# A change to a kernel

A Trainium2 kernel in raw Bass. Each change is traced through the code before it is run; then its result is given, and at the end why.

## The inputs

From the reference program:

~~~python
D_MODEL = 1024
BATCH = 1
SEQ = 256
DEPTH = 1
GRID_W = 64
CTX_LEN = 256
N_BRANCH = 3
BRANCH_WIDTH = D_MODEL // 2
POOL_WINDOWS = (2, 4, 8, 16)
POOL_GROUPS = len(POOL_WINDOWS)
POOL_GROUP_DIM = BRANCH_WIDTH // POOL_GROUPS
DIFF_HEAD_DIM = 64
DIFF_HEADS = BRANCH_WIDTH // (2 * DIFF_HEAD_DIM)
DIFF_V_DIM = 2 * DIFF_HEAD_DIM
DIFF_QK_WIDTH = DIFF_HEADS * 2 * DIFF_HEAD_DIM
DIFF_V_WIDTH = DIFF_HEADS * DIFF_V_DIM
ROPE_AXIS_FREQS = DIFF_HEAD_DIM // 4
ROPE_THETA = 10000.0
Q_BLOCK = 128
RWKV_HEAD = 64
RWKV_HEADS = BRANCH_WIDTH // RWKV_HEAD
RWKV_WIDTH = RWKV_HEADS * RWKV_HEAD
DECAY_LORA = 64
AAA_LORA = 64
GATE_LORA = 128
RWKV_SPLITS = (RWKV_WIDTH, RWKV_WIDTH, RWKV_WIDTH, 2 * DECAY_LORA, 2 * AAA_LORA, GATE_LORA)
RWKV_IN = 3 * RWKV_WIDTH + 2 * DECAY_LORA + 2 * AAA_LORA + GATE_LORA
IN_SPLITS = (BRANCH_WIDTH, DIFF_QK_WIDTH, DIFF_QK_WIDTH, DIFF_V_WIDTH, RWKV_IN, N_BRANCH * D_MODEL)
N_GROUPS = 4
EXPERTS_PER_GROUP = 8
TOP_K = 2
N_MOD = 6
def setup_inputs(seed=0):
    out = dict(first_inputs(seed))
    for name, value in second_inputs(seed + 1).items():
        if name != "x":
            out[name + "_2"] = value
    return out
def setup_inputs(seed=0):
    import zlib
    import numpy as np
    out = dict(_drawn_inputs(seed))
    spreads = {}
    factors = {'norm1_g': 2.801,
     'pool_scale': 2.903,
     'q_norm_g': 6.383,
     'k_norm_g': 5.819,
     'lambda_qk': 8.0,
     'subln_g': 4.424,
     'decay_w2': 4.473,
     'aaa_a2': 3.102,
     'k_k': 3.183,
     'gn_w': 6.814,
     'gn_b': 7.977,
     'mla_q_norm_2': 8.0,
     'mla_kv_norm_2': 8.0,
     'na_rel_bias_2': 28.394,
     'swa_sinks_2': 56.404}
    for name, (base, spread) in spreads.items():
        noise = np.random.default_rng([zlib.crc32(name.encode()), seed]).standard_normal(out[name].shape)
        drawn = base * np.exp(spread * noise) if base else spread * noise
        out[name] = jnp.asarray(drawn.astype(out[name].dtype))
    for name, factor in factors.items():
        out[name] = (out[name] * factor).astype(out[name].dtype)
    return out
~~~

## The kernel

This version passes the check below. Parts that the changes do not touch are left out, as marked.

~~~python
import math
from contextlib import ExitStack
import numpy as np
import concourse.bass as bass
from concourse import mybir
F32 = mybir.dt.float32
U32 = mybir.dt.uint32
I32 = mybir.dt.int32
ALU = mybir.AluOpType
ACT = mybir.ActivationFunctionType
AX = mybir.AxisListType.X
P = 128
D = 1024
KD = D // P
SEQ = 256
CTX = 256
T = CTX + SEQ
LAT = slice(CTX, T)
# ... lines 19 to 63 left out
def constants():
# ... lines 65 to 70 left out
    c["cos64"], c["sin64"], c["perm64"] = _rope(32, 64)
# ... lines 72 to 77 left out
        before = a < b if d == 0 else a > b
        upto = a <= b if d == 0 else a >= b
        after = a > b if d == 0 else a < b
# ... lines 81 to 91 left out
    c["swa"] = np.concatenate([seen, far[:P], seen, far[P:]], 1)
    c["number"] = np.arange(P, dtype=np.float32)[:, None]
    cnt = []
    for w in POOL_WINDOWS:
        lo = np.clip(np.arange(SEQ) - w // 2, 0, SEQ - 1)
        hi = np.clip(np.arange(SEQ) + w // 2 - 1, 0, SEQ - 1)
        cnt.append(1.0 / (hi - lo + 1))
# ... lines 99 to 106 left out
LATE = ("cnt", "swa")
# ... lines 108 to 126 left out
DOWN = [range(lo, min(lo + 4, FH)) for lo in range(0, FH, 4)]
# ... lines 128 to 151 left out
class Side:
# ... lines 153 to 158 left out
        self.base, self.it, self.step = {}, None, {}
    def at(self, key, value):
        if self.it is None or key not in self.step:
# ... lines 162 to 175 left out
    def does(self, ins):
        ins.then_inc(self.chain, 1)
        self.n_chain += 1
        self.eng.wait_ge(self.chain, self.at("chain_" + self.name, self.n_chain))
# ... lines 180 to 184 left out
def build(nc, dram, out):
    with ExitStack() as ctx:
# ... lines 187 to 189 left out
        def S(name):
            if name not in sems:
                sems[name] = ctx.enter_context(nc.semaphore(name))
            return sems[name]
        ring = sb("ring", RING * TILE)
# ... lines 195 to 205 left out
        small = sb("small", 180)
        item_expert = sb("item_expert", SPARE + 1, I32)
        idx = sb("idx", 32, U32)
        eps_c = sb("eps_c", 3)
        lane_start = sb("lane_start", COLS, I32)
        tots = At[:, KD * T:KD * T + SLOTS].rearrange("p (x c) -> p x c", x=8)
        MX, LM, GNC = 148, 80, 96
        neglam = small[:, LM + 4:LM + 5]
        c0t = small[:, 128:143]
        oneka = small[:, 144:148]
        negsink = small[:, 64:80]
        strips = small[:, GNC:GNC + 32]
        banks = [ctx.enter_context(nc.psum_tensor(f"bank{i}", [P, 512], F32)) for i in range(8)]
        H = Ht[:, :].rearrange("p (k t) -> p k t", k=KD)
        A = At[:, 0:KD * T].rearrange("p (k t) -> p k t", k=KD)
        def C(name):
            o, w = CONST_AT[name]
            return con[:, o:o + w]
# ... lines 224 to 226 left out
        def region(base, cols, pattern=None, **kw):
            v = arena[:, base:base + cols]
            return v.rearrange(pattern, **kw) if pattern else v
        slots_x = [ring[:, i * TILE:(i + 1) * TILE] if i < RING else region(EXTRA + (i - RING) * TILE, TILE)
                   for i in range(BODY)]
        id2 = C("eye64")
        ident, ones, blk = C("ident"), C("ones"), C("blk")
# ... lines 234 to 254 left out
        merged = [A[:, k, 0:CTX] for k in (5, 6, 7, 4)] + [sw[:, 1536 + 256 * i:1792 + 256 * i] for i in range(2)] + [
# ... lines 256 to 280 left out
        dch = small[:, 0:64].rearrange("p (x c) -> p x c", x=8)
        g_out = A[:, 0:4, 0:CTX]
# ... lines 283 to 297 left out
        def decay_of(h, step):
            c = chunks(step)
            at = small[h, c[0]:c[0] + 1]
# ... lines 301 to 326 left out
        before, item_row = region(4936, NE), region(4968, SPARE + 1)
# ... lines 328 to 354 left out
        osb = A
# ... lines 356 to 369 left out
        oq = region(0, 2048, "p (j t) -> p j t", j=8)
        okk = region(2048, 512)
# ... lines 372 to 382 left out
        rtmp = region(ATT2, 256)
        cnt_c, swa_c = region(16640, 1024), region(5120, 2 * T)
        def keys_at(x):
            lo, hi = (512 * (x - 1), 4096 + 512 * (x - 1)) if x else (19456, 19968)
            at = region(lo, 1)
            return [bass.AP(at.tensor, at.offset + CH * z, [at.ap[0], (hi - lo, 2), (2 * CH, NCH // 2), (1, CH)]) for z in range(2)]
        def rate_and_key(x):
            return keys_at(x) if x < 4 else keys_at(x)[::-1]
        def key_pair(x, c):
            lo, hi = (512 * (x - 1), 4096 + 512 * (x - 1)) if x else (19456, 19968)
            return region((lo if c < NCH // 2 else hi) + 2 * CH * (c % (NCH // 2)), 2 * CH)
        marks = {}
        def work(u, base):
            at = lambda o: [region(base + o + 512 * i, 512) for i in range(2)]
            return dict(p=at(1024 * (u % 3)), t=at(3072 + 1024 * (u % 2)),
                        nm=small[:, MX + 8 * (u % 4):MX + 8 * (u % 4) + 2],
                        den=small[:, MX + 8 * (u % 4) + 2:MX + 8 * (u % 4) + 4],
                        inv=small[:, MX + 8 * (u % 4) + 4:MX + 8 * (u % 4) + 6],
                        aux=small[:, MX + 8 * (u % 4) + 6:MX + 8 * (u % 4) + 8])
        def pair(u, base, qk, nk, pv, to, bias=None, sink=None, comb=False, need=()):
            return dict(work(u, base), qk=qk, nk=nk, pv=pv, out=to, bias=bias, sink=sink, comb=comb, need=need)
# ... lines 404 to 431 left out
        def swa_pairs():
            out = []
            for j in range(8):
                for qt in range(2):
                    qs = slice(qt * P, (qt + 1) * P)
                    band = swa_c[:, qt * T:(qt + 1) * T].rearrange("p (s t) -> p s t", s=2)
                    out.append(pair(len(out), ATT2, [(oq[r, j, qs], okk[r, :]) for r in HALF], T,
                                    [lambda x, g=g: ov[:, x, g * 64:(g + 1) * 64] for g in range(2)],
                                    oo[:, j, qs], bias=[band, band], need=(("band_in", 16),), sink=j))
            return out
        scored = {}
        block = ctx.enter_context(nc.Block())
        def barrier(side, name, k):
            me = side if isinstance(side, str) else side.name
            eng = {"pe": nc.tensor, "act": nc.scalar, "dve": nc.vector}[me]
            if me != "pe":
                if side.n_back:
                    eng.wait_ge(side.back, side.n_back)
                if side.n_chain:
                    eng.wait_ge(side.chain, side.n_chain)
            eng.nop().then_inc(S(f"{me}_at_phase"), 1)
            for other in ("pe", "act", "dve"):
                if other != me:
                    eng.wait_ge(S(f"{other}_at_phase"), k)
        @block.tensor
        def _(pe):
            st = {"n": 0, "rr": 0, "unit": 0, "loop": None, "banks": 8, "full": full, "back": back, "ring": ring_full, "free": tile_free}
# ... lines 459 to 461 left out
            def at(key, v):
                if st["loop"] is None:
# ... lines 464 to 466 left out
            def job(reader, own=False):
                b = 7 if own else st["rr"] % st["banks"]
                st["rr"] += not own
                if last_user[b] is not None:
# ... lines 471 to 473 left out
            def done(j, last):
                b, reader = j
                last.then_inc(st["full"], 1)
                st["n"] += 1
                gave[reader] += 1
                last_user[b] = (reader, gave[reader])
                reads[reader].append((banks[b], st["n"]))
            def drained(*who):
                for w in who or ("act", "dve"):
                    if gave[w]:
                        pe.wait_ge(st["back"][w], at("back_" + w, gave[w]))
            def unit(n=1):
# ... lines 486 to 489 left out
                    pe.wait_ge(st["ring"][t % len(st["ring"])], at("tile", 16 * (t // len(st["ring"]) + 1)))
                st["unit"] += n
                if o + n == UPT:
                    st["free"].append(st["n"] + 1)
                if st["ring"] is ring_x:
# ... lines 495 to 497 left out
            def mm(o, l, r, start, stop, **kw):
                return nc.tensor.matmul(o, l, r, start=start, stop=stop, **kw)
            def phase(k):
                if st["n"]:
                    pe.wait_ge(full, st["n"])
                barrier("pe", "", k)
# ... lines 504 to 537 left out
            def norm(name, sq, cols, halves=False, between=None, each=None):
# ... lines 539 to 551 left out
                for k in range(KD):
# ... lines 553 to 556 left out
                    if each is not None:
                        each(k)
                if between is not None:
# ... lines 560 to 577 left out
            def project(m_tiles, cols, reader, normed=None):
                n = cols.stop - cols.start
                for m in range(m_tiles):
                    j = job(reader)
                    for k in range(KD):
                        if normed and m == 0:
                            normed_in(normed, k, True, True)
                        last = mm(banks[j[0]][:, 0:n], unit(), A[:, k, cols], k == 0, k == KD - 1)
                    done(j, last)
            def pair_tile(m):
                w = unit(UPT)
                st["free"][-1] = st["n"] + 4
                block = lambda i, h, k: w[:, (8 * i + 4 * h + k) * P:(8 * i + 4 * h + k + 1) * P]
                first, second = slice(0, CTX), slice(CTX, T)
                x11, x21, x22, t3 = (lambda k, h=h, c=c: A[:, 4 * h + k, c] for h, c in
# ... lines 593 to 620 left out
            def project_tok(reader, src=A, between=lambda i: None):
                w = [unit(4) for _ in range(KD)]
                st["free"][-2] = st["free"][-1] = st["n"] + 4
# ... lines 624 to 629 left out
            def attention(name, pairs, between=lambda u: None):
                n = len(pairs)
                turned = {}
                scored[name] = []
                for u in range(n + 3):
                    if u < n:
                        it = pairs[u]
                        js = [job("act"), job("act")]
                        last = [None, None]
                        for c in range(0, it["nk"], SEQ):
                            for x in range(2):
                                l, r = it["qk"][x]
                                last[x] = mm(banks[js[x][0]][:, c:c + SEQ], l, r[:, c:c + SEQ], True, True)
                        for x in range(2):
                            done(js[x], last[x])
                        scored[name].append(([reads["act"][-2], reads["act"][-1]], gave["act"]))
                    if 0 <= u - 2 < n:
                        it = pairs[u - 2]
                        for x in range(len(it["pv"])):
                            pe.wait_ge(S("prob_" + name), len(it["pv"]) * (u - 2) + x + 1)
                            j = job("act")
                            for c in range(it["nk"] // P):
                                last = nc.tensor.transpose(banks[j[0]][:, c * P:(c + 1) * P],
                                                           it["p"][x][:, c * P:(c + 1) * P], ident)
                            done(j, last)
                        turned[u - 2] = gave["act"]
                    if 0 <= u - 3 < n:
                        it = pairs[u - 3]
                        pe.wait_ge(back["act"], turned[u - 3])
                        j = job("dve")
                        nk = it["nk"] // P
                        rows = HALF if len(it["pv"]) == 2 else (slice(0, P),)
                        for c in range(nk):
                            for x in range(len(it["pv"])):
                                last = mm(banks[j[0]][rows[x], 0:P], it["pv"][x](c), it["t"][x][:, c * P:(c + 1) * P],
                                          c == 0, c == nk - 1)
                        done(j, last)
                    between(u)
# ... lines 668 to 684 left out
            def ffn_down(n, name):
                q = n // 2
                marks["down_" + name] = []
                x11, x21, t3, x22 = (lambda k, lo=lo, c=c: hid[:, lo + k, c * q:(c + 1) * q]
                                     for lo, c in ((0, 0), (FH, 0), (0, 1), (FH, 1)))
                t1, t2, t4 = (lambda k, z=z: z[:, k, :] for z in hsums[n])
                tile = FT
                for m in range(KD // 2):
                    js = [None] * 7
                    for part, ks in enumerate(DOWN):
                        w = unit(UPT)
                        final = part == len(DOWN) - 1
                        if final:
                            st["free"][-1] = st["n"] + 7
# ... lines 699 to 722 left out
            def ffn(n, name, normed):
                marks[name] = dict(gave)
                marks["tile_" + name] = st["unit"] // UPT
                for f in range(FT):
                    w = unit(UPT)
                    st["free"][-1] = st["n"] + 4
# ... lines 729 to 731 left out
                    x11, x21, x22 = (lambda k, h=h, c=c: A[:, 4 * h + k, c] for h, c in
# ... lines 733 to 735 left out
                    def product(o, l, r, k_normed=None):
                        for k in range(4):
                            if f == 0 and k_normed is not None:
# ... lines 739 to 779 left out
            project(4, LAT, "act", "n1")
            project(4, LAT, "act")
# ... lines 782 to 795 left out
            def rwkv_tile(m):
                if m < NRW:
                    project(1, LAT if m < RW_K or m == RW_G else slice(0, T), "dve")
                else:
                    for k in range(KD):
                        unit()
                    st["free"][-1] = st["n"]
            for x in range(8):
# ... lines 804 to 813 left out
                src = q_in[:, x, :] if x < 4 else k_in[:, x - 4, LAT]
                j = job("dve")
                last = mm(banks[j[0]][:, 0:SEQ], C("perm64"), src, True, True)
# ... lines 817 to 829 left out
            attention("diff", diff_pairs(), second_slab)
# ... lines 831 to 856 left out
            def gated(m, n):
                j = job("act")
                for k in range(KD):
                    last = mm(banks[j[0]][:, 0:SEQ], unit(), A[:, k, LAT], k == 0, k == KD - 1)
# ... lines 861 to 870 left out
            for what, of in BEHIND:
                if what == "mods":
                    for g in of:
                        modulation(g)
                else:
                    for m in of:
# ... lines 877 to 880 left out
            phase(1)
# ... lines 882 to 1061 left out
            norm("n2", sq_m, LAT, between=second_context)
            js = [job("dve"), job("dve")]
            for k in range(KD):
                normed_in("n2", k, False, True)
                for i in range(2):
                    last = mm(banks[js[i][0]][:, 0:36], A[:, k, CTX + i * P:CTX + (i + 1) * P],
# ... lines 1068 to 1070 left out
            for half in range(2):
                for i in range(2):
                    j = job("act")
                    for k in range(4):
                        last = nc.tensor.transpose(banks[j[0]][:, k * P:(k + 1) * P],
                                                   A[:, 4 * half + k, CTX + i * P:CTX + (i + 1) * P], ident)
# ... lines 1077 to 1081 left out
            mm(b[:, 0:32], C("tri"), msk[:, 0, :], True, True)
            mm(b[:, 32:64], ones, msk[:, 0, :], True, False)
            mm(b[:, 32:64], C("tri"), msk[:, 1, :], False, True)
# ... lines 1085 to 1133 left out
            mm(b[0:NE, 32:33], C("tri")[0:NE, 0:NE], lcol[0:NE, 0:1], True, True)
            mm(b[0:NE, 33:34], C("tri")[0:NE, 0:NE], lcol[0:NE, 1:2], True, True)
            last = mm(b[:, 34:35], ones[0:NE, :], lcol[0:NE, 1:2], True, True)
            done(j, last)
            normal = {x: st[x] for x in ("unit", "ring", "free")}
            st.update(unit=0, ring=ring_x, free=free_first)
# ... lines 1140 to 1168 left out
            mm(b[0:1, 4 * n:5 * n], C("number")[0:NE, :], in_item[0:NE, :], True, True)
# ... lines 1170 to 1178 left out
            drained()
# ... lines 1180 to 1182 left out
            st.update(n=PER["n"], unit=BODY * UPT, rr=0, full=full_x, back=back_x, ring=ring_x, free=free_x)
# ... lines 1184 to 1186 left out
            with nc.tensor.Fori(0, n_rounds) as it:
                st["loop"] = (it, {"back_act": PER["act"], "back_dve": PER["dve"], "tile": 16})
                marks["expert"] = dict(gave)
                drained("act")
# ... lines 1191 to 1199 left out
                turned = gave["act"]
# ... lines 1201 to 1203 left out
                pe.wait_ge(st["back"]["act"], at("back_act", turned))
# ... lines 1205 to 1215 left out
            drained("dve")
# ... lines 1217 to 1230 left out
            for half in range(2):
                for g in range(4):
                    k = 2 * g + half
                    last = mm(banks[j[0]][32 * g:32 * g + 32, :], w[k][:, 0:32], A[:, k, :], half == 0, half == 1)
            done(j, last)
            def latent_sums(i):
                if i == 1:
                    pe.wait_ge(back["dve"], marks["proj2"]["dve"] + 5)
                    j = job("dve")
                    last = mm(banks[j[0]][:, 0:SEQ], C("perm32"), krt[:, LAT], True, True)
# ... lines 1241 to 1259 left out
            st["free"][-2] = st["free"][-1] = st["n"]
# ... lines 1261 to 1280 left out
            for g in range(4):
                j = job("dve")
                last = mm(banks[j[0]][64:96, :], C("perm32")[64:96, 64:96], qf[64:96, 2 * g:2 * g + 2, LAT], True, True)
# ... lines 1284 to 1290 left out
            phase(2)
            attention("even", even_pairs())
            phase(3)
            out_proj(lambda k: osb[:, k, :], T, "res_n4")
            norm("n4", sq_b, slice(0, T))
            ffn(T, "f0", "n4")
            norm("n5", A, slice(0, T))
            marks["proj3"] = dict(gave)
            copied = []
            def turned(x):
                pe.wait_ge(back["act"], copied[x])
                j = job("dve")
                last = mm(banks[j[0]][:, 0:SEQ], C("perm64"), okk[:, LAT] if x == 8 else oq[:, x, :], True, True)
                done(j, last)
            for x in range(9):
                project(1, slice(0, T) if x == 8 else LAT, "act", "n5" if x == 0 else None)
                copied.append(gave["act"])
                if x > 1:
# ... lines 1309 to 1326 stand in the diff
            ffn(SEQ, "f1", "n6")
            assert st["unit"] == N_TILES * UPT, (st["unit"] / UPT, N_TILES)
        @block.scalar
        def _(act):
            a = act_s
            f = nc.scalar.activation
            act.nop().then_inc(back_x["act"], PER["act"])
            act.dma_start(par[:, :], dram["par"]).then_inc(S("params_in"), 16)
            act.dma_start(con[:, 0:2 * P], dram["con"][:, 0:2 * P]).then_inc(S("params_in"), 16)
            act.dma_start(arena[:, ATT:ATT + 4096], dram["xin"]).then_inc(S("x_in"), 16)
            act.wait_ge(S("params_in"), 32)
            def norm(name, sq, cols, after=None, halves=False, pairs=None):
                n = cols.stop - cols.start
                f(small[:, LM + 6:LM + 7], eps_c[:, 0:1], ACT.Sqrt)
                if halves:
                    a.signals(f(sq[:, :, 0:CTX], H[:, :, 0:CTX], ACT.Square), "context_squared")
                for k in range(KD):
                    if halves:
                        act.wait_ge(back["dve"], marks[after]["dve"] + k // 2 + 1)
                        a.signals(f(sq[:, k, LAT], H[:, k, LAT], ACT.Square), "squared_" + name)
# ... lines 1347 to 1353 left out
                a.gives(f(rs_t[:, 0:n // 4], b[:, 0:n // 4], ACT.Sqrt, bias=eps_c[:, 0:1], scale=1.0 / D))
            def modulate(name, cols, shift):
                late = name == "n1"
                for k in range(KD):
# ... lines 1358 to 1365 left out
                    sc = coef[:, 2 * k:2 * k + 1] if shift is not None else Q("final_norm", k)
                    bias = shift[:, 2 * k:2 * k + 1] if shift is not None else 0.0
                    a.signals(f(A[:, k, LAT], A[:, k, LAT], ACT.Identity, bias=bias, scale=sc), "normed_" + name)
                for k in range(KD) if late else ():
                    c = 2 * k + 1
                    a.signals(f(A[:, k, 0:CTX], A[:, k, 0:CTX], ACT.Identity, bias=shift[:, c:c + 1],
                                scale=coef[:, c:c + 1]), "normed_ctx_" + name)
            def copies(n, dst, scale=1.0):
                for x in range(n):
                    b = a.take()
                    o = dst(x)
                    a.given(f(o, view(b, o), ACT.Copy, scale=scale))
            def view(b, o):
                n = o.free_size()
                v = b[:, 0:n]
                if len(o.shape) == 3:
                    v = v.rearrange("p (a b) -> p a b", b=o.shape[2])
                return v
            def attention(name, pairs, between=lambda u: None):
                n = len(pairs)
                for u in range(n + 2):
                    if u < n:
# ... lines 1388 to 1394 stand in the diff
                                      scale=1.0 if it["bias"] is None else -1.0, accum_out=it["den"][:, x:x + 1]))
                    if 0 <= u - 2 < n:
                        it = pairs[u - 2]
                        for x in range(len(it["pv"])):
                            b = a.take()
                            a.given(f(it["t"][x][:, 0:it["nk"]], b[:, 0:it["nk"]], ACT.Copy))
                    between(u)
            act.wait_ge(S("eps_set"), 1)
            c_of = lambda n: Q(n, 0, 16).rearrange("p (k x) -> p k x", x=2)
            a.signals(f(cond1[:, :, 0:2], c_of("c1"), ACT.Silu), "silu_c")
            f(Q("c2", 0, 16), Q("c2", 0, 16), ACT.Silu).then_inc(S("second_silu"), 1)
            def modulation(x):
                if x % KD == KD - 1:
                    b = a.take()
                    a.given(f(rs_t[:, :], b[:, :], ACT.Copy))
            copies(KD, lambda k: H[:, k, :])
# ... lines 1411 to 1419 left out
            copies(4, lambda j: pool_in[:, j, :])
            copies(4, lambda j: q_in[:, j, :])
            copies(4, lambda j: k_in[:, j, :])
            copies(4, lambda i: v_in[:, i, :])
            act.wait_ge(S("lam_dots"), 1)
            a.signals(f(small[:, LM + 2:LM + 4], small[:, LM:LM + 2], ACT.Exp), "lam_exp")
            for x in range(8):
# ... lines 1427 to 1433 left out
                a.gives(f(rs2[:, x % 2, 0:n], b[:, 0:n], ACT.Sqrt, bias=eps_c[:, 2:3] if x < 4 else eps_c[:, 0:1],
# ... lines 1435 to 1451 left out
            attention("diff", diff_pairs(), second_slab)
# ... lines 1453 to 1456 left out
            for h in range(4):
                b = a.take()
                a.given(f(dstd[:, h, :], b[:, 0:SEQ], ACT.Sqrt, bias=eps_c[:, 0:1], scale=1.0 / P))
# ... lines 1460 to 1475 left out
            def early(lo, hi):
                for i in range(lo, hi):
# ... lines 1478 to 1481 left out
            for x in range(8):
                act.wait_ge(S("cumulated"), x + 1)
                f(dch[:, x, :], tots[:, x, :], ACT.Exp, scale=LOG_DECAY)
                f(e1, cumt, ACT.Exp, scale=LOG_DECAY)
                f(e2, e4, ACT.Exp, scale=LOG_DECAY)
                a.signals(f(e3, cumt, ACT.Exp, scale=-LOG_DECAY), "exps")
                early(TAKEN[x], TAKEN[x + 1])
            barrier(a, "", 1)
            for step in range(NCH):
# ... lines 1491 to 1501 left out
                for level in range(4):
                    for hh in range(2):
                        b = a.take()[:, :].rearrange("p (j n) -> p j n", j=4)
                        lo = 0 if level < 3 else 64
                        a.given(f(SC[hh]["MA"][:, :, lo:128], b[:, :, lo:128], ACT.Copy))
# ... lines 1507 to 1525 left out
            a.signals(f(small[:, GNC:GNC + 16], small[:, GNC:GNC + 16], ACT.Sqrt, bias=eps_c[:, 1:2], scale=1.0 / 64),
# ... lines 1527 to 1532 left out
            norm("n2", sq_m, LAT, after="res_n2")
            modulate("n2", LAT, mod1[:, 48:64])
# ... lines 1535 to 1537 left out
            f(small[:, LM + 6:LM + 7], eps_c[:, 0:1], ACT.Exp)
            for half in range(2):
# ... lines 1540 to 1542 left out
                if half == 0:
                    act.wait_ge(S("group_max"), 1)
                    for i in range(2):
                        ins = f(r8[:, 180 + 4 * i:184 + 4 * i], logit[:, i, 0:4], ACT.Exp, bias=r8[:, 168 + i:169 + i],
# ... lines 1547 to 1549 left out
            f(r8[:, 174:176], r8[:, 172:174], ACT.Exp).then_inc(S("top_exp"), 1)
# ... lines 1551 to 1556 left out
            for k in range(0, DENSE, 2):
                b = a.take()
                a.given(f(A[:, k, :], b[:, :], ACT.Copy))
# ... lines 1560 to 1588 left out
            copies(1, lambda i: nav[:, i, :])
            for x in range(2):
                b = a.take()
                a.gives(f(mla_rk if x else rs_t[:, :], b[:, :], ACT.Sqrt, bias=eps_c[:, 0:1],
                          scale=1.0 / (256 if x == 0 else 128)))
            copies(3, lambda i: nav[:, 1 + i, :])
# ... lines 1595 to 1597 left out
            copies(1, lambda j: pair_first[0], 64 ** -0.5)
# ... lines 1599 to 1601 left out
            copies(1, lambda j: pair_first[1], 64 ** -0.5)
            copies(1, lambda j: pair_first[0])
# ... lines 1604 to 1606 left out
            copies(1, lambda j: pair_first[1])
            barrier(a, "", 2)
            act.dma_start(arena[:, 14336 + CTX:18432 + CTX], dram["nab"]).then_inc(S("bias_in"), 16)
            attention("even", even_pairs())
            barrier(a, "", 3)
            norm("n4", sq_b, slice(0, T), after="res_n4")
            modulate("n4", slice(0, T), mod2a[:, 48:64])
            def ffn(n, name):
                q = n // 2
                for m in range(FT):
                    z = fbufs[n][m % 2]
                    b = a.take()
                    a.given(f(z[:, 7, :], b[:, 0:q], ACT.Copy))
                    for half in range(2):
                        act.wait_ge(S("gate_summed_" + name), 2 * m + half + 1)
                        f(z[:, half, :], z[:, half, :], ACT.Silu).then_inc(S("gate_silu_" + name), 1)
            ffn(T, "f0")
            norm("n5", A, slice(0, T), pairs="f0")
            act.dma_start(swa_c, dram["swa"]).then_inc(S("band_in"), 16)
            act.dma_start(gains, dram["fin"]).then_inc(S("gains_in"), 16)
# ... lines 1627 to 1635 stand in the diff
            f(small[:, LM + 6:LM + 7], eps_c[:, 0:1], ACT.Sqrt)
            for m in range(KD // 2):
                b, n = marks["turned_out"][m]
                act.wait_ge(full, n)
                for i in range(2):
                    ins = f(A[:, 2 * m + i, LAT], b[:, i * SEQ:(i + 1) * SEQ], ACT.Square,
                            accum_out=token_sq[:, 4 * i + m:4 * i + m + 1])
                ins.then_inc(S("token_squares"), 1)
            act.wait_ge(S("token_sums"), 1)
            f(token_root, token_sum, ACT.Sqrt, bias=eps_c[:, 0:1], scale=1.0 / D).then_inc(S("token_roots"), 1)
            act.wait_ge(S("token_inverses"), 1)
            for i in range(2):
                f(res[:, i, 0:512].rearrange("p (m c) -> p m c", m=2), A[:, 4 * i:4 * i + 2, 0:CTX], ACT.Copy,
                  scale=token_inv[:, i:i + 1]).then_inc(S("scaled_out_act"), 1)
# ... lines 1650 to 1654 left out
        def _(dve):
# ... lines 1656 to 1658 left out
            ADD, SUB, MUL, MAX, EQ = ALU.add, ALU.subtract, ALU.mult, ALU.max, ALU.is_equal
            dve.nop().then_inc(back_x["dve"], PER["dve"])
            v.does(V.memset(small[:, :], 0.0))
            v.does(V.memset(cond1, 0.0))
            v.does(V.memset(eps_c[:, 0:1], EPS))
            v.does(V.memset(eps_c[:, 2:3], 64 * EPS))
            v.signals(V.memset(eps_c[:, 1:2], GN_EPS), "eps_set")
# ... lines 1666 to 1674 left out
            def norm(name, cols, m, part, g=None):
                n = cols.stop - cols.start
                late = name == "n1"
                def coefficients():
                    sc = m[:, 16 * part:16 * part + 16]
                    v.does(ts(coef[:, 0:16], sc, 1.0, None, ADD))
                    if g is not None:
                        cv = coef[:, 0:16].rearrange("p (k x) -> p k x", x=2)
                        v.does(tt(cv, cv, g.unsqueeze(2).broadcast_to((P, KD, 2)), MUL))
                if m is not None and not late:
# ... lines 1685 to 1689 left out
                if late:
                    for k in range(KD):
                        ins = tt(A[:, k, cols], H[:, k, cols], spread[:, 0:n], MUL)
# ... lines 1693 to 1696 left out
                    v.signals(V.memset(small[:, LM + 5:LM + 6], 0.0), "coef_n1")
                    for k in range(1, KD, 2):
                        ts(A[:, k, LAT], A[:, k, LAT], coef[:, 2 * k:2 * k + 1], m[:, 2 * k:2 * k + 1], MUL, ADD)\
                            .then_inc(S("normed_odd_n1"), 1)
                    return
                for k in range(KD + 1):
                    if k < KD:
                        ins = tt(A[:, k, cols], H[:, k, cols], spread[:, 0:n], MUL)
# ... lines 1705 to 1716 left out
                    z = A[:, y, 0:CTX] if both else A[:, y, LAT]
                    c = 2 * y + 1 if both else 2 * y
                    if m is None:
# ... lines 1720 to 1724 left out
            def attention(name, pairs, between=lambda u: None):
                n = len(pairs)
                for u in range(n + 4):
                    if 0 <= u - 4 < n:
                        it = pairs[u - 4]
                        b = v.take()
                        v.given(V.tensor_copy(it["out"], b[:, 0:P]))
                    between(u - 1)
                    if u < n:
                        it = pairs[u]
                        nk, nm = it["nk"], it["nm"]
                        of = lambda z: z.rearrange("p (g j) -> p j g", g=2)[:, it["sink"], :]
                        for sem, count in it["need"]:
                            dve.wait_ge(S(sem), count)
                        for x, (b, count) in enumerate(scored[name][u][0]):
                            dve.wait_ge(full, count)
                            if it["bias"] is None:
                                ins = V.tensor_reduce(nm[:, x:x + 1], b[:, 0:nk], AX, MAX, negate=True)
                            else:
                                scores = b[:, 0:nk].rearrange("p (s t) -> p s t", s=2)
                                first = 3e38 if it["sink"] is None else of(negsink)[:, x:x + 1]
# ... lines 1746 to 1756 stand in the diff
                        dve.wait_ge(back["act"], scored[name][u - 1][1])
                        if it["sink"] is not None:
                            v.does(tt(it["den"], it["den"], it["aux"], ADD))
                        v.does(V.reciprocal(inv, it["den"]))
                        if it["comb"]:
                            v.does(tt(inv[:, 1:2], inv[:, 1:2], neglam, MUL))
                            v.does(ts(p[1], p[1], inv[:, 1:2], None, MUL))
                            stt(out=p[0], in0=p[0], scalar=inv[:, 0:1], in1=p[1], op0=MUL, op1=ADD)\
                                .then_inc(S("prob_" + name), 1)
                        else:
                            for x in range(2):
                                ts(p[x][:, 0:nk], p[x][:, 0:nk], inv[:, x:x + 1], None, MUL)\
                                    .then_inc(S("prob_" + name), 1)
                dve.wait_ge(back["dve"], v.n_back)
            def rotate(dst, cos, sin, tmp, name=None, rows=slice(0, P)):
                b = v.take()[rows, 0:dst.free_size()]
                if len(dst.shape) == 3:
                    b = b.rearrange("p (h t) -> p h t", h=dst.shape[1])
                v.gives(tt(tmp, b, sin, MUL))
                v.does(tt(dst, dst, cos, MUL))
                ins = tt(dst, dst, tmp, ADD)
                v.signals(ins, name) if name else v.does(ins)
# ... lines 1779 to 1787 left out
            for g, w in enumerate(POOL_WINDOWS):
                dve.wait_ge(back["act"], marks["proj1"]["act"] + g + 1)
                v.does(V.tensor_copy(pads[0][:, 16:272], pool_in[:, g, :]))
                src, half, lo, hi = pads[0], 1, 1, 287
# ... lines 1792 to 1803 left out
                v.signals(tt(w1a[:, g, :], w1a[:, g, :], pool_in[:, g, :], SUB), "pool_diff")
# ... lines 1805 to 1808 left out
            for x in range(2):
                v.does(tt(pads[0][:, 0:64], lq[:, 2 * x, :], lq[:, 2 * x + 1, :], MUL))
                v.does(V.tensor_reduce(small[:, LM + x:LM + x + 1], pads[0][:, 0:64], AX, ADD))
            v.signals(V.memset(small[:, LM + 5:LM + 6], 0.0), "lam_dots")
            dve.wait_ge(S("lam_exp"), 1)
            v.does(tt(neglam, small[:, LM + 3:LM + 4], small[:, LM + 2:LM + 3], SUB))
            v.does(ts(neglam, neglam, LAM_INIT, None, SUB))
# ... lines 1816 to 1843 left out
            for x in range(8):
                n = SEQ if x < 4 else T
                src = q_in[:, x, :] if x < 4 else k_in[:, x - 4, :]
                lat = q_in[:, x, :] if x < 4 else k_in[:, x - 4, LAT]
# ... lines 1848 to 1858 left out
                rotate(lat, C("cos64"), C("sin64"), pads[2][:, 0:SEQ], "rotated")
# ... lines 1860 to 1865 left out
            v.signals(V.memset(small[:, LM + 5:LM + 6], 0.0), "shifted")
# ... lines 1867 to 1880 left out
            def early(lo, hi):
                for i in range(lo, hi):
# ... lines 1883 to 1885 left out
            attention("diff", diff_pairs(), second_slab)
            v.signals(V.memset(small[:, LM + 5:LM + 6], 0.0), "diff_evac")
# ... lines 1888 to 1895 left out
            for jt in range(4):
                r = RKs[:, jt, :]
                v.does(tt(r, AG[:, jt, LAT], AG[:, 4 + jt, LAT], ADD))
                v.does(ts(r, r, Q("k_a", jt), oneka[:, jt:jt + 1], MUL, ADD))
                v.does(ts(r, r, oneka[:, jt:jt + 1], None, ADD))
                v.does(tt(r, r, u_k[:, jt, LAT], MUL))
                v.does(stt(out=r, in0=r, scalar=Q("r_k", jt), in1=u_r[:, jt, :], op0=MUL, op1=MUL))
            early(0, TAKEN[0])
            for x in range(8):
                d, jt = divmod(x, 4)
                lw, ag = LW[:, x, :], AG[:, x, :]
                v.does(V.tensor_tensor_scan(cumt, C("restart"), lw, 0.0, MUL, ADD))
                c3, l3 = (z.rearrange("p (c n) -> p c n", c=NCH) for z in (cumt, e4))
                v.does(V.tensor_copy(tots[:, x, :], c3[:, :, CH - 1]))
                if d == 0:
                    ins = tt(e4, cumt, lw, SUB)
                else:
                    v.does(tt(l3, tots[:, x, :].unsqueeze(2).broadcast_to((P, NCH, CH)), c3, SUB))
# ... lines 1914 to 1923 left out
                tt(ARL[:, x, :, 64:128], e1[:, LAT].rearrange("p (c n) -> p c n", c=4),
# ... lines 1925 to 1932 left out
            barrier(v, "", 1)
            for step in range(NCH):
# ... lines 1935 to 1938 left out
                def masked(d, hh, b, lo):
                    return tt(SC[hh]["SK"][:, d, :, lo:lo + 64], j4(b)[:, :, lo:lo + 64],
                              bc(C("stack")[:, d * P + lo:d * P + lo + 64]), MUL)
# ... lines 1942 to 1947 left out
                for hh in range(2):
                    across.append(v.take())
                    tt(SC[hh]["Ad"], j4(across[hh], 256), bc(C("diag")[:, 0:64]), MUL).then_inc(S("diagonal_in"), 1)
# ... lines 1951 to 1961 left out
                for hh in range(2):
                    v.given(tt(SC[hh]["Ao"], j4(across[hh], 256), bc(C("diag")[:, 64:128]), MUL))
# ... lines 1964 to 1998 left out
            mean, var = small[:, GNC + 16:GNC + 32], small[:, GNC:GNC + 16]
# ... lines 2000 to 2002 left out
            v.does(tt(y16, y16, b16(mean), SUB))
# ... lines 2004 to 2016 left out
            for jt in range(4):
                b = v.take()
                v.gives(tt(bon[:, 0:SEQ], b[:, 0:SEQ], u_v[:, jt, LAT], MUL))
# ... lines 2020 to 2025 left out
            def residual(m, part, cols, x=None):
                n = cols.stop - cols.start
                for k in range(KD):
                    b = v.take()
                    if cols.start == 0:
# ... lines 2031 to 2033 left out
                        v.given(stt(out=H[:, k, LAT], in0=b[:, LAT], scalar=m[:, c:c + 1], in1=H[:, k, LAT],
                                    op0=MUL, op1=ADD))
                    else:
                        c = 16 * part + 2 * k
                        v.given(stt(out=H[:, k, LAT], in0=b[:, 0:SEQ], scalar=m[:, c:c + 1], in1=H[:, k, LAT],
                                    op0=MUL, op1=ADD))
                dve.wait_ge(back["dve"], v.n_back)
            residual(mod1, 2, LAT)
            norm("n2", LAT, mod1, 4, Q("norm2_g", 0, 8))
# ... lines 2043 to 2051 left out
            v.does(ts(r8[:, 196:204], C("iota")[:, 0:8], float(SLOTS), None, MUL))
            v.does(tt(ranks.rearrange("p (x c) -> p x c", x=8), C("iota").unsqueeze(1).broadcast_to((P, 8, SLOTS)),
# ... lines 2054 to 2064 left out
            v.does(tt(oh, C("iota")[:, 0:4].unsqueeze(1).broadcast_to((P, 2, 4)),
# ... lines 2066 to 2072 left out
            v.signals(tt(r8[:, 172:174], t8[:, :, 1], t8[:, :, 0], SUB), "top_two")
# ... lines 2074 to 2076 left out
            v.does(tt(hit, C("iota")[:, 0:NE].unsqueeze(1).broadcast_to((P, 4, NE)),
# ... lines 2078 to 2093 left out
            def chosen(pair, to, weighted):
                for i in range(2):
                    for x in range(2):
                        c = slice(SLOTS * x, SLOTS * (x + 1))
                        at = bass.ds(pair * 2 + x, 1)
                        if weighted:
                            ins = ts(to[:, i, c], C("iota"), picked[:, i, at], weight[:, i, at], EQ, MUL)
                        else:
                            ins = ts(to[:, i, c], C("iota"), picked[:, i, at], None, EQ)
# ... lines 2103 to 2108 left out
            v.signals(ts(before[0:NE, :], C("tri")[0:NE, 0:NE], lcol[0:NE, 0:1], None, MUL), "counted")
# ... lines 2110 to 2123 left out
            v.does(ts(item64, C("iota")[:, 0:SPARE + 1], 1.0, float(SLOTS), ADD, MUL))
# ... lines 2125 to 2127 left out
            v.signals(V.memset(small[:, LM + 5:LM + 6], 0.0), "listed")
            row, of_spares = C("iota")[0:1, 0:FIRST + SPARE + 1], lcol[0:1, 5:6]
# ... lines 2130 to 2135 left out
            v.does(tt(moved, moved, behind, SUB))
# ... lines 2137 to 2139 left out
            v.does(tt(lcol[0:NE, 7:8], lcol[0:NE, 7:8], lcol[0:NE, 4:5], SUB))
            spots = C("iota")[0:NE, 0:SPARE + 1]
# ... lines 2142 to 2147 left out
            v.signals(V.memset(small[:, LM + 5:LM + 6], 0.0), "spare_cut")
# ... lines 2149 to 2152 left out
            for k in range(1, DENSE, 2):
                b = v.take()
                v.given(V.tensor_copy(A[:, k, :], b[:, :]))
# ... lines 2156 to 2158 left out
            v.does(tt(lane(picked), b[:, 0:2 * n].rearrange("p (i n) -> p i n", i=2),
                      item64.unsqueeze(1).broadcast_to((P, 2, n)), SUB))
# ... lines 2161 to 2164 left out
            v.signals(V.memset(small[:, LM + 5:LM + 6], 0.0), "spare_listed")
# ... lines 2166 to 2217 left out
            for k2 in range(4):
                b = v.take()[:, :].rearrange("p (k t) -> p k t", k=2)
                for x in range(2):
                    k = 2 * k2 + x
                    c = 16 * 5 + 2 * k
                    ins = stt(out=H[:, k, LAT], in0=b[:, x, :], scalar=mod1[:, c:c + 1], in1=H[:, k, LAT],
# ... lines 2224 to 2226 left out
            def weights_summed(name, m, part):
# ... lines 2228 to 2231 left out
                if part == 0:
                    dve.wait_ge(ring_full[t % RING], 16 * (t // RING + 1))
                    v.does(tt(s1, a21, a22, ADD))
                    v.signals(tt(s2, s1, a11, SUB), "weights_summed_" + name)
                else:
                    tt(s3, a11, a21, SUB).then_inc(S("weights_summed_" + name), 1)
                    v.own["weights_summed_" + name] += 1
                    v.signals(tt(s4, a12, s2, SUB), "weights_summed_" + name)
# ... lines 2240 to 2266 left out
            rotate(krt[:, LAT], C("cos32"), C("sin32"), rot_t[:, 0:SEQ])
# ... lines 2268 to 2278 left out
            x11, x12, x21, x22 = (A[:, 4 * h:4 * h + 4, c] for h in range(2) for c in (slice(0, CTX), slice(CTX, T)))
            t1, t2, t4 = pair_tokens
            v.signals(tt(t1, x12, x11, SUB), "tokens_summed_na")
            v.signals(tt(t2, x22, t1, SUB), "tokens_summed_na")
            dve.wait_ge(back["act"], marks["nav"])
            v.signals(tt(x12, x22, x12, SUB), "tokens_summed_na")
            v.signals(tt(t4, t2, x21, SUB), "tokens_summed_na")
# ... lines 2286 to 2293 left out
            for g in range(4):
                rotate(qf[R32, 2 * g:2 * g + 2, LAT], turn(C("cos32")), turn(C("sin32")),
# ... lines 2296 to 2298 left out
            barrier(v, "", 2)
            v.does(V.memset(no_bias, 0.0))
            attention("even", even_pairs())
            barrier(v, "", 3)
# ... lines 2303 to 2306 left out
            def hidden_summed(n, name, ks):
# ... lines 2308 to 2312 left out
                v.signals(tt(t1, x12, x11, SUB), "hidden_summed_" + name)
                v.signals(tt(t2, x22, t1, SUB), "hidden_summed_" + name)
                v.signals(tt(x12, x22, x12, SUB), "hidden_summed_" + name)
                v.signals(tt(t4, t2, x21, SUB), "hidden_summed_" + name)
            def add_pair(n, name, m, mod):
# ... lines 2318 to 2338 left out
                v.gives(tt(u1, u4, got(), SUB))
                v.signals(add(1, 0, u1), "pair_added_" + name)
            def gained(m):
# ... lines 2342 to 2345 left out
                v.given(tt(A[:, m:KD:4, 0:CTX], b[:, :].rearrange("p (i c) -> p i c", i=2),
# ... lines 2347 to 2363 left out
            def ffn(n, name, normed, mod):
                q = n // 2
                half = lambda h, c: A[:, 4 * h:4 * h + 4, c]
# ... lines 2367 to 2371 left out
                v.signals(tt(t1, x12, x11, SUB), "tokens_summed_" + name)
                dve.wait_ge(S("normed_" + normed), KD // (1 if n == T else 2))
                dve.wait_ge(S(("normed_ctx_" if n == T else "normed_odd_") + normed), KD // (1 if n == T else 2))
                v.signals(tt(t2, x22, t1, SUB), "tokens_summed_" + name)
                v.signals(tt(t3, x22, x12, SUB), "tokens_summed_" + name)
                tt(t4, t2, x21, SUB).then_inc(S("tokens_summed_" + name), 1)
                for m in range(FT):
# ... lines 2379 to 2383 left out
                    v.gives(tt(z[:, 0:5:4, :], p1, two(b), ADD))
                    dve.nop().then_inc(S("gate_summed_" + name), 1)
                    weights_summed(name, m + 1, 0)
                    b = v.take()
                    v.does(tt(z[:, 5:7, :], z[:, 4:5, :].broadcast_to((P, 2, q)), two(b), ADD))
                    v.gives(tt(z[:, 3, :], z[:, 5, :], b[:, q:n], ADD))
                    weights_summed(name, m + 1, 1)
                    b = v.take()
                    tt(z[:, 1, :], z[:, 6, :], b[:, 0:q], ADD).then_inc(S("gate_summed_" + name), 1)
                    v.gives(tt(z[:, 2, :], z[:, 5, :], b[:, q:n], SUB))
                    dve.wait_ge(S("gate_silu_" + name), 2 * m + 2)
                    tt(hid[:, m, 0:n].rearrange("p (c t) -> p c t", c=2), z[:, 0:2, :], z[:, 2:4, :], MUL)\
                        .then_inc(S("hidden_" + name), 1)
                down(n, name, mod)
# ... lines 2398 to 2406 stand in the diff
            weights_summed("f1", 0, 1)
            norm("n6", LAT, mod2b, 4)
            ffn(SEQ, "f1", "n6", mod2b)
            gained(KD // 2 - 1)
            v.signals(V.tensor_reduce(token_sum, token_sq.rearrange("p (i m) -> p i m", i=2), AX, ADD), "token_sums")
            dve.wait_ge(back["dve"], v.n_back)
            dve.wait_ge(S("token_roots"), 1)
            v.signals(V.reciprocal(token_inv, token_root), "token_inverses")
            for i in range(2):
                ts(res[:, i, 512:1024].rearrange("p (m c) -> p m c", m=2), A[:, 4 * i + 2:4 * i + 4, 0:CTX],
                   token_inv[:, i:i + 1], None, MUL).then_inc(S("scaled_out_dve"), 1)
        @block.sync
        def _(sp):
            w = dram["w"]
            def load(t, src=None):
                s = t % RING
                return sp.dma_start(ring[:, s * TILE:(s + 1) * TILE], w[t] if src is None else src)\
                    .then_inc(ring_full[s], 16)
            def straight(lo, hi):
                for t in range(lo, hi):
# ... lines 2427 to 2469 left out
def pack(inputs):
# ... lines 2471 to 2490 left out
    for what, of in BEHIND:
        behind += [mods[i] for i in of] if what == "mods" else [z for m in of for n in range(2) for z in gated(m, n)]
# ... lines 2493 to 2556 left out
    return {"w": stream, "par": par, "con": np.concatenate([con[n] for n, _ in CONST_WIDTHS], 1),
            "cnt": np.concatenate([con["cnt"], rows(g["lambda_qk"])], 1), "swa": con["swa"],
# ... lines 2559 to 2571 left out
~~~

## The check

Each version is built for the chip and then run in the instruction-level simulator with its race detector on. The run must end, and the outputs must be finite and agree with the reference within bounds. A version can fail by a data race, a semaphore race, a deadlock, NaN or inf, wrong values, a read of memory that it has not written, or a refusal by the build. The simulator fills memory that was never written with NaN and refuses most reads of bytes that still belong to an earlier tile.

## Change 1, to the kernel above

~~~diff
--- before.py
+++ after.py
@@ -1309,18 +1309,19 @@
                     turned(x - 2)
             turned(7)
             w = unit(8)
-            st["free"][-1] = st["n"] + 2
+            st["free"][-1] = st["n"] + 4
             j = job("act")
-            for i in range(4):
-                for k in range(KD):
-                    last = mm(banks[j[0]][:, i * P:(i + 1) * P], A[:, k, i * P:(i + 1) * P],
-                              w[:, k * P:(k + 1) * P], k == 0, k == KD - 1)
-                if i == 0:
-                    turned(8)
-            done(j, last)
-            drained()
-            phase(4)
-            attention("swa", swa_pairs())
+            def odd_values(lo, hi):
+                for i in range(lo, hi):
+                    for k in range(KD):
+                        last = mm(banks[j[0]][:, i * P:(i + 1) * P], A[:, k, i * P:(i + 1) * P],
+                                  w[:, k * P:(k + 1) * P], k == 0, k == KD - 1)
+                return last
+            odd_values(0, 1)
+            turned(8)
+            odd_values(1, 2)
+            pe.wait_ge(S("rotated_odd"), 9)
+            attention("swa", swa_pairs(), lambda u: done(j, odd_values(2, 4)) if u == 0 else None)
             drained()
             out_proj(lambda k: oo[:, k, :], SEQ, "res_n6")
             norm("n6", sq_b, LAT)
@@ -1388,7 +1389,8 @@
                         it = pairs[u]
                         for x in range(2):
                             act.wait_ge(S("max_" + name), 2 * u + x + 1)
-                            if x == 0 and it["sink"] is not None:
+                            if x == 1 and it["sink"] is not None:
+                                act.wait_ge(S("sink_" + name), u + 1)
                                 f(it["aux"], it["aux"], ACT.Exp)
                             b = a.take()
                             a.given(f(it["p"][x][:, 0:it["nk"]], b[:, 0:it["nk"]], ACT.Exp, bias=it["nm"][:, x:x + 1],
@@ -1627,9 +1629,8 @@
             modulate("n5", slice(0, T), mod2b[:, 0:16])
             copies(8, lambda j: oq[:, j, :], 64 ** -0.5)
             copies(1, lambda j: okk)
-            copies(1, lambda j: region(2560, 512))
-            barrier(a, "", 4)
-            attention("swa", swa_pairs())
+            f(small[:, LM + 6:LM + 7], eps_c[:, 0:1], ACT.Exp)
+            attention("swa", swa_pairs(), lambda u: copies(1, lambda j: region(2560, 512)) if u == 0 else None)
             norm("n6", sq_b, LAT, after="res_n6")
             modulate("n6", LAT, mod2b[:, 48:64])
             ffn(SEQ, "f1")
@@ -1746,11 +1747,10 @@
                                 ins = V.tensor_tensor_reduce(out=scores, in0=scores, in1=it["bias"][x], scale=-1.0,
                                                              scalar=first, op0=ADD, op1=ALU.min,
                                                              accum_out=nm[:, x:x + 1])
-                            if it["sink"] is None:
-                                ins.then_inc(S("max_" + name), 1)
+                            ins.then_inc(S("max_" + name), 1)
                         if it["sink"] is not None:
-                            v.does(ins)
-                            tt(it["aux"], nm, of(negsink), SUB).then_inc(S("max_" + name), 2)
+                            dve.wait_ge(S("max_" + name), 2 * u + 2)
+                            tt(it["aux"], nm, of(negsink), SUB).then_inc(S("sink_" + name), 1)
                     if 0 <= u - 1 < n:
                         it = pairs[u - 1]
                         nk, p, inv = it["nk"], it["p"], it["inv"]
@@ -2398,9 +2398,8 @@
             ffn(T, "f0", "n4", mod2a)
             norm("n5", slice(0, T), mod2b, 1)
             for x in range(9):
-                rotate(okk[:, LAT] if x == 8 else oq[:, x, :], C("cos64"), C("sin64"), rtmp)
+                rotate(okk[:, LAT] if x == 8 else oq[:, x, :], C("cos64"), C("sin64"), rtmp, "rotated_odd")
             v.does(ts(negsink, Q("sinks", 0, 16), -1.0, None, MUL))
-            barrier(v, "", 4)
             attention("swa", swa_pairs())
             residual(mod2b, 2, LAT)
             weights_summed("f1", 0, 0)
~~~

### Trace

1. The hunks in order.
- PE: `phase(4)`, one `drained()` and the single value projection loop go. The projection into bank `j` becomes `odd_values`, with token tiles 0 and 1 before attention and tiles 2 and 3 in `between(0)`. The tile release goes from +2 to +4, and `pe.wait_ge(S("rotated_odd"), 9)` is new.
- ACT attention: the sink Exp on `aux` moves from x = 0 to x = 1, behind `sink_swa`.
- ACT main: the copy to `region(2560, 512)` moves into attention at u = 0, `barrier(a, "", 4)` goes, and a one-column Exp into `small[:, 86:87]` is added.
- DVE attention: each reduce increments `max_` by 1. The DVE then waits on `max_`, and the aux subtract increments `sink_`.
- DVE main: rotations signal `rotated_odd`, and `barrier(v, "", 4)` goes.

2. Does the reader order on ACT match PE? PE calls `job("act")` for j, then turned(8) calls `job("dve")` and `done`. Attention at u = 0 then takes two act jobs and finishes both, and only then does `between(0)` call `done(j, ...)`. Since `reads[reader].append` happens in `done`, the act list after the okk copy is score 0, score 1, values. ACT takes exp x=0, exp x=1, then `copies(1, ...)` at `between(0)`. The orders are equal, and no take gets the wrong bank.

3. Is the release of the weight tile right? With n at `unit(8)`, turned(8) is n+1, the two scores are n+2 and n+3, and j is n+4. `st["free"][-1] = st["n"] + 4` names exactly the last matmul that reads `w`. The preceding nine projections use 72 units and this one 8. 80 is a multiple of 16, the UPT that `pair_tile` indexes, so the entry overwritten is this tile's.

4. Can bank j be handed out again before its `done`? `rr` advances by one for j, one for turned(8) and two for the scores. That is four consecutive banks out of `st["banks"]`, which is 8 here, so j is untouched until `last_user[b]` is set.

The four 128-column groups in it each run k = 0..7 to the end before the next start. The Trainium skill's PSUM page says `first_mm` clears bits, not data, over the bank. The finished groups keep their sums and are never added to again, so splitting them in time is harmless.

5. What replaces `drained()` for PE's score operands? `qk` reads `oq[r, j, qs]` and `okk[r, :]`.
- All nine rotations end in `v.signals(ins, name)`. The rotation of oq 0..7 and of `okk[:, LAT]` gives the count 9, and nothing else printed increments `rotated_odd`.
- The context half of okk is only copied by ACT. `turned(8)` has `pe.wait_ge(back["act"], copied[8])`, which follows that copy.
Both halves are ordered.

6. Is `ov` written before PE reads it? Its new writer is the ACT copy at `between(0)`. The first `pv` read is at u = 3, after `pe.wait_ge(back["act"], turned[0])`. `turned[0]` is `gave["act"]` at u = 2, which counts j. The copy's own increment is therefore inside that wait.

7. Counts on the DVE side. `scored[0][1]` is taken before `done(j)`, so it covers exactly the two exps of u = 0. ACT's increments go exp, exp, copy, so the DVE may proceed after the exps. `scored[1][1]` includes the copy. Both match ACT's sequence.

8. The max and sink handshake, first trip. The x = 0 reduce makes `max_swa` 1, and x = 1 makes it 2. ACT at x = 0 waits for 1 and reads only bank 0 and `nm[:, 0:1]`, while the DVE works on another bank. The DVE waits for 2, then writes aux from both nm columns, so `sink_swa` is 1. ACT at x = 1 waits for max 2 and sink 1.
Trip u = 7: max 15 and 16, sink 8. Last trip u = 15: max 31 and 32, sink 16. Only the DVE increments either, so no wait can be met by another source.

9. Is aux ready for `den + aux`? The DVE waits on `back["act"]` for both exps. The aux Exp carries no increment, but precedes the x = 1 exp on ACT. The PSUM page gives ScalarE's queue as strict FIFO, and the older code also left this Exp without an increment ahead of exps on the same engine. That older use alone does not prove completion. However, the x = 1 exp comes behind the aux Exp on an engine with no reordering, so its increment covers both. No inversion appears.
Could slot reuse bite instead? aux and nm return after four trips; at trip u the DVE has already awaited unit u-2's exps and used u-4's aux. No.

10. Which memory did the barrier protect? `rtmp` is `region(ATT2, 256)`, inside `p[0]` of unit 0. ACT first writes `p[0]` after `max_swa` ≥ 1, and the DVE reaches that reduce only past the last `rotate`, whose `v.signals` completion is awaited. Elsewhere, `v.signals(tt(t1, ...))` feeding t2 directly relies on that same await.
FFN buffers possibly under ATT2 were last read before `norm("n5")`. Scores follow those PE reads in program order, and ACT takes a score before writing.

11. Does `oo` disturb A while `odd_values(2, 4)` reads it? The definition of `oo` is left out. Even if it shared A, the first output copy is at DVE trip 4, after a full count from PE's u = 3, later than the u = 0 matmuls.

12. Can the queues block one another? ACT's oq and okk copies need only projections; turned(8) needs the okk copy; rotation 8 needs turned(8); PE needs rotation 8. Scores, reduces and exps follow. `done(j)` in `between(0)` needs no engine. ACT's copy waits for it after its exps, while the DVE's u = 1 work needs only scores. No cycle.

13. Remaining items. `small[:, 86]` lies outside negsink (64:80) and MX (148 up), and ACT alone reuses it as scratch. `negsink` is written under `v.does` before attention. No printed line waits for an `_at_phase` count of 4. The sync engine's later lines are left out and the diff does not touch them.

14. Nothing found fails. The riskiest new access is PE's read of `ov`, whose writer now runs inside attention. It is closed by `pe.wait_ge(back["act"], turned[u - 3])`. The aux Exp at x = 1 is second, closed by the following exp's increment on the FIFO engine. The forecast is that the version passes.

Verdict before the run: it passes the check (chance of passing: 87 in 100).

### Result

The version passed the check. It also gave the right result on a Trainium2 chip.

## Why change 1 passed

A near version failed with a data race:

~~~text
RaceCondition: Single-core race (core 0)
WRITE(ring) without proper synchronization with prior op READ(ring) which is PE instruction #7115, but this WRITE is only synchronized with PE instructions through #7105. The current op is SDMA packets on HWDGE queue of SP (qSPDynamicHW) engines 0,1,2,3,4,5,6,7,8,9,10,11,12,13,14,15 (#364 on engine 0).
Prior Instruction I-8127 :  PE Matmult out=[dt.float32@bank6_set+384:[[512, 128], [1, 128]]] in=[dt.float32@ring_set+9216:[[12288, 128], [1, 128]], dt.float32@normed_set+384:[[4160, 128], [1, 128]]] start_tensor_calc=True stop_tensor_calc=False tile_size=(128, 128) tile_position=(0, 0) 
[cut]
~~~

From that version to this one:

~~~diff
--- before.py
+++ after.py
@@ -1310,5 +1310,5 @@
             turned(7)
             w = unit(8)
-            st["free"][-1] = st["n"] + 2
+            st["free"][-1] = st["n"] + 4
             j = job("act")
             def odd_values(lo, hi):
~~~

The change delays the last reads of the odd value weight tile. `odd_values(2, 4)`, with token tiles 2 and 3, now runs in `between` at u = 0, behind unit 0's scores, so the tile's release must move too.

With n the count at `unit(8)`, `turned(8)` finishes as n+1, the two scores as n+2 and n+3, and `done(j, ...)` as n+4. `st["free"][-1] = st["n"] + 4` frees the ring slot only after the last matmul that reads `w`.

The near version kept `+ 2`, the count of the first score. That value was right in the kernel before, where `turned(8)` gave n+1 and `done(j, last)` n+2 after all four token tiles.

The message fits. The unordered reader, PE #7115, writes `bank6` at +384 from `normed` at +384 with start set: i = 3, k = 0. Unit 0 issues four score matmuls and i = 2 issues eight. If the ids are consecutive, #7105 is the last matmul of score x = 0, which is n+2. The writer is a DMA on SP's queue, likely the reload of that slot.

The rule is from the code: the release count must be no lower than that of the tile's last reader. The message confirms it. The near version on a chip: not run.

The trace in hindsight. The forecast was right. Step 3 decided it: "n at `unit(8)`, turned(8) is n+1, the two scores are n+2 and n+3, and j is n+4" recounts correctly, and the near version's race at `+ 2` is what it excludes. Step 14 ranked the `ov` read as riskiest; the shown failure lay in the release instead. One clause of step 12 is false: "the DVE's u = 1 work needs only scores". That trip also waits at `dve.wait_ge(back["act"], scored[name][u - 1][1])` for unit 0's exps, as step 7 says; ACT issues those before its copy, so the step's "No cycle" still holds. Step 3's UPT of 16 and step 10's reading that `v.signals` awaits completion rest on left-out definitions, and step 4's eight banks on the printed initial value. Step 11 leaves `oo` undefined. The simulator pass settles these doubts for the checker; the chip run gave the right result.

To carry over. When part of a projection is deferred past other finished jobs, recount the release of its weight tile: every `done` now placed before the last matmul that reads the tile moves the release count by one.
